# A change to a kernel

A Trainium2 kernel in raw Bass. Each change is traced through the code before it is run; then its result is given, and at the end why.

## The inputs

From the reference program:

~~~python
D_MODEL = 1024
BATCH = 1
SEQ = 512
DEPTH = 2
CTX_LEN = 256
GRID_W = 64
N_POOL_GROUPS = 4
POOL_GROUP = 128
POOL_WIDTH = N_POOL_GROUPS * POOL_GROUP
POOL_WINDOWS = (2, 4, 8, 16)
GLA_HEADS = 4
GLA_DK = 64
GLA_DV = 128
GLA_KW = GLA_HEADS * GLA_DK
GLA_VW = GLA_HEADS * GLA_DV
GATE_RANK = 16
GATE_TAU = 16.0
CHUNK = 64
D_FF = 2816
N_MOD = 9
EPS = 1e-6
OFF_K = 0
OFF_V = OFF_K + GLA_KW
OFF_AF = OFF_V + GLA_VW
OFF_AB = OFF_AF + GATE_RANK
OFF_Q = OFF_AB + GATE_RANK
OFF_R = OFF_Q + GLA_KW
OFF_POOL = OFF_R + GLA_VW
OFF_GP = OFF_POOL + POOL_WIDTH
OFF_GG = OFF_GP + D_MODEL
IN_COLS = OFF_GG + D_MODEL
kernel_name = "hybrid_pool_gla_macaron_dit"
_drawn_inputs = setup_inputs
def setup_inputs(seed: int = 0) -> dict:
    key = jax.random.key(seed)
    ks = jax.random.split(key, 24)
    f32 = jnp.float32
    L = DEPTH
    def nrm(k, shape, fan):
        return jax.random.normal(k, shape, f32) * (fan ** -0.5)
    def near_one(k, shape):
        return 1.0 + 0.02 * jax.random.normal(k, shape, f32)
    def small(k, shape, s):
        return s * jax.random.normal(k, shape, f32)
    return {
        "x": jax.random.normal(ks[0], (BATCH, SEQ, D_MODEL), f32),
        "c": jax.random.normal(ks[1], (BATCH, D_MODEL), f32),
        "ctx": jax.random.normal(ks[2], (BATCH, CTX_LEN, D_MODEL), f32),
        "c_ctx": jax.random.normal(ks[3], (D_MODEL,), f32),
        "w_mod": nrm(ks[4], (L, D_MODEL, N_MOD * D_MODEL), D_MODEL),
        "b_mod": small(ks[5], (L, N_MOD * D_MODEL), 0.02),
        "norm_w": near_one(ks[6], (L, 3, D_MODEL)),
        "ffn1_up": nrm(ks[7], (L, D_MODEL, 2 * D_FF), D_MODEL),
        "ffn1_down": nrm(ks[8], (L, D_FF, D_MODEL), D_FF),
        "w_in": nrm(ks[9], (L, D_MODEL, IN_COLS), D_MODEL),
        "w_af_up": nrm(ks[10], (L, GATE_RANK, GLA_KW), GATE_RANK),
        "b_af": small(ks[11], (L, GLA_KW), 0.1),
        "w_ab_up": nrm(ks[12], (L, GATE_RANK, GLA_KW), GATE_RANK),
        "b_ab": small(ks[13], (L, GLA_KW), 0.1),
        "gla_norm_w": near_one(ks[14], (L, GLA_DV)),
        "pool_w": nrm(ks[15], (L, N_POOL_GROUPS, POOL_GROUP, POOL_GROUP), POOL_GROUP),
        "pool_scale": near_one(ks[16], (L, POOL_WIDTH)),
        "w_br_pool": nrm(ks[17], (L, POOL_WIDTH, D_MODEL), POOL_WIDTH),
        "w_br_gla": nrm(ks[18], (L, GLA_VW, D_MODEL), GLA_VW),
        "w_out": nrm(ks[19], (L, D_MODEL, D_MODEL), D_MODEL),
        "ffn2_up": nrm(ks[20], (L, D_MODEL, 2 * D_FF), D_MODEL),
        "ffn2_down": nrm(ks[21], (L, D_FF, D_MODEL), D_FF),
        "final_norm_w": near_one(ks[22], (D_MODEL,)),
    }
def setup_inputs(seed=0):
    import zlib
    import numpy as np
    out = dict(_drawn_inputs(seed))
    spreads = {}
    factors = {'b_af': 3.124, 'b_ab': 3.597, 'gla_norm_w': 8.0, 'pool_scale': 6.014, 'final_norm_w': 2.82}
    for name, (base, spread) in spreads.items():
        noise = np.random.default_rng([zlib.crc32(name.encode()), seed]).standard_normal(out[name].shape)
        drawn = base * np.exp(spread * noise) if base else spread * noise
        out[name] = __import__('jax').numpy.asarray(drawn.astype(out[name].dtype))
    for name, factor in factors.items():
        out[name] = (out[name] * factor).astype(out[name].dtype)
    return out
~~~

## The kernel

This version passes the check below. Parts that the changes do not touch are left out, as marked.

~~~python
from contextlib import ExitStack
import numpy as np
import concourse.bass as bass
from concourse import mybir
P = 128
D = 1024
SEQ = 512
CTX = 256
NT = SEQ + CTX
DEPTH = 2
GRID_W = 64
GRID_H = SEQ // GRID_W
WINDOWS = (2, 4, 8, 16)
HEADS = 4
DK = 64
DV = 128
KW = HEADS * DK
# ... lines 18 to 37 left out
MODC = N_MOD * DC
# ... lines 39 to 45 left out
JOB_COLS = 2 * 2 * P // BLK
# ... lines 47 to 120 left out
def gla_slot(l, kind, pr=0, i=0):
# ... lines 122 to 140 left out
def build(nc, t):
    plan = make_plan()
    ctx = ExitStack()
    def sem(name):
        return ctx.enter_context(nc.semaphore(name))
    def sb(name, shape, dt=F32):
        return ctx.enter_context(nc.sbuf_tensor(name, shape, dt))
# ... lines 148 to 155 left out
    masks = sb("masks", [P, 2, 2 * P], U8)
# ... lines 157 to 162 left out
    class Layout:
        def __init__(self):
            self.stack, self.n = ExitStack(), 0
        def __call__(self, name, shape, dt=F32):
            return self.stack.enter_context(nc.sbuf_tensor(name, shape, dt))
# ... lines 168 to 214 left out
    qbd = lay("qbd", [P, 2, 2, NT])
# ... lines 216 to 220 left out
    kt = lay("kt", [P, 2, NT])
    att = lay("att", [P, 2, 2 * P])
# ... lines 223 to 249 left out
    ps = ctx.enter_context(nc.psum_tensor("ps", [P, 8 * 512], F32))
    def bank(b, c0=0, n=512):
        return ps[:, 512 * b + c0:512 * b + c0 + n]
    def pair_ps(b, s, part, rows=P):
        t0, n = part
        c = 512 * (3 * b + s) if t0 == 0 else 512 * (3 * b + 2) + CTX * s
        return ps[0:rows, c:c + n]
# ... lines 257 to 320 left out
    s_ready = sem("s_ready")
    att_ready = sem("att_ready")
# ... lines 323 to 338 left out
    dve_step = sem("dve_step")
# ... lines 340 to 357 left out
    def at_least(eng, s, value):
        if not isinstance(value, int) or value > 0:
            eng.wait_ge(s, value)
# ... lines 361 to 363 left out
    def first_mod_ps(j):
        b = FIRST_BANKS[(j - VEC_JOBS) // 2]
        return ps[0:2, 512 * b + 2 * P * (j % 2):512 * b + 2 * P * (j % 2 + 1)]
    class Steps:
        def __init__(self, eng, s):
            self.eng, self.s, self.n = eng, s, 0
        def link(self, ins):
            self.n += 1
            ins.then_inc(self.s, 1)
            self.eng.wait_ge(self.s, self.n)
# ... lines 374 to 387 left out
    def following(ph):
        nxt = plan[plan.index(ph) + 1]
        return nxt, {"proj": 1}.get(nxt["kind"], 2 * nxt["ffn"])
    def norm_parts(nxt):
        before = plan[plan.index(nxt) - 1] if nxt is not plan[0] else nxt
# ... lines 393 to 412 left out
    def fill_ps(j, part):
        return bank((3, 5)[j % 2]) if part[0] == 0 else bank(7 if j == FILL - 1 else (4, 2)[j % 2], 0, CTX)
# ... lines 415 to 423 left out
    def jobs_pending(ph):
        before = plan[plan.index(ph) - 1] if ph is not plan[0] else ph
        return before if before["jobs"] and ph is not plan[0] else None
    def batches_before(ph):
        return sum(1 for p in plan[:plan.index(ph)] if p["jobs"])
# ... lines 429 to 444 left out
                if unit - u0 in UNIT_JOBS:
                    job, g = UNIT_JOBS[unit - u0]
                    if job == "z":
                        z_products(pe, l, p0, g)
                    else:
                        transpose_v(pe, l, p0, g)
                unit += 1
    def z_products(pe, l, p0, g):
        pr, d = g // 2, g % 2
        at_least(pe, misc_free, MISC * l + g)
        pe.wait_ge(pair_free, p0 + 2)
        pe.wait_ge(s_mix, 16 * 4 * (l + 1))
        for t0, c in BOTH:
            mm = nc.tensor.matmul(ps[:, 3072 + t0:3072 + t0 + c], wup[0:2 * RANK, d, pr * P:(pr + 1) * P],
                                  alow[0:2 * RANK, t0:t0 + c], start=True, stop=True)
        mm.then_inc(misc_ready, 1)
    def transpose_v(pe, l, p0, g):
        pe.wait_ge(misc_free, MISC * l + 4 + g)
        pe.wait_ge(pair_free, p0 + 4 + g // 2)
        for b in range(NBLK):
            mm = nc.tensor.transpose(bank(6, b * P, P), vf[:, g % 2, b * P:(b + 1) * P], ident[:])
        mm.then_inc(misc_ready, 1)
    def pool_ps(g):
        return 3 if g % 2 == 0 else 5
    def pool_products(pe, l, p0, g):
        if g == 0:
            pe.wait_ge(fill_free, (FILL - 1) * (l + 1))
        if g == 1:
            pe.wait_ge(pair_free, p0)
        pe.wait_ge(pooled, 4 * l + g + 1)
        pe.wait_ge(s_poolw, 16 * (l + 1))
        pe.wait_ge(misc_free, MISC * l + 8 + max(0, g - 1))
        for t0, c in parts_of("proj", l, "u"):
            mm = nc.tensor.matmul(ps[:, 512 * pool_ps(g) + t0:512 * pool_ps(g) + t0 + c], poolw[:, g, :],
                                  u[:, g, t0:t0 + c], start=True, stop=True)
        mm.then_inc(misc_ready, 1)
    def fill_tensor(pe, l, u0, p0, unit_products):
        gla = gla_tensor(pe, l, p0)
        due = next(gla)
        def between(slot):
            nonlocal due
            while due <= slot:
                due = next(gla, NEVER)
        for j, (what, _, _, _) in enumerate(fill_units()):
            unit = u0 + AHEAD + j
            if j < 2:
                pe.wait_ge(pair_free, p0 + 4 + j)
            else:
                pe.wait_ge(fill_free, (FILL - 1) * l + j - 1)
            outs = [(pt, fill_ps(j, pt)) for pt in parts_of("proj", l, what)]
            mm = unit_products(unit, unit % 2, DC, hhi, hlo, outs, None, lambda slot: between(SLOTS * j + slot))
            mm.then_inc(w_used, 1)
        between(NEVER - 1)
    def o_before(l, pr):
        return 2 * sum(blocks(i) for i in range(l)) + pr * blocks(l)
    def kend(pr):
        return bsum[:, 0:2, :] if pr else kend0
    def kend_bank(pr, i):
        return 1 if pr else (0, 1, 6, 7)[i]
    def gla_tensor(pe, l, p0):
        nb = blocks(l)
        def transpose_kend(pr, i):
            d, half = KEND_ORDER[i]
            pe.wait_ge(kend_ready, 4 * l + 2 * pr + d + 1)
            if pr:
                pe.wait_ge(kpad_ready, 8 * l + 4 * pr + i)
            for b in range(NBLK // 2):
                t0 = (3 * half + b) * P
                mm = nc.tensor.transpose(bank(kend_bank(pr, i), b * P, P), kend(pr)[:, d, t0:t0 + P], ident[:])
            mm.then_inc(kend_t, 1)
        def kv_products(pr, s):
            kv0 = (2 * l + pr) * KV_STEPS
            at_least(pe, kv_used, kv0 + s - 1)
            for d, order in enumerate((FWD, BWD)):
                c = order[s]
                for h in range(2):
                    r = slice(h * DK, (h + 1) * DK)
                    mm = nc.tensor.matmul(bank(s % 2, d * DV, DV)[r], kpad[:, d, c // 2, c % 2, r],
                                          vt[:, c // 2, (2 * pr + h) * DV:(2 * pr + h + 1) * DV], start=True, stop=True)
            mm.then_inc(kv_ready, 1)
        def scores(pr, b):
            ob = o_before(l, pr)
            at_least(pe, att_ready, ob + b - 1)
# ... lines 528 to 535 stand in the diff
            pe.wait_ge(att_ready, ob + b + 1)
            at_least(pe, o_used, ob + b)
            o = bank(0, 0, 2 * P)
            terms = [(o[:, h * P:(h + 1) * P], vt[:, b, (2 * pr + h) * DV:(2 * pr + h + 1) * DV],
                      att[:, b % 2, h * P:(h + 1) * P]) for h in range(2)]
            for half in range(2):
                c = 2 * b + half
                for d, order in enumerate((FWD, BWD)):
                    if c != order[0]:
                        terms.append((o.rearrange("p (h c) -> p h c", h=2)[:, :, half * CHUNK:(half + 1) * CHUNK],
                                      states[:, d, c, :],
                                      qbd[:, d, :, c * CHUNK:(c + 1) * CHUNK]))
            for n, (out, lhsT, rhs) in enumerate(terms):
                mm = nc.tensor.matmul(out, lhsT, rhs, start=(n == 0), stop=(n == len(terms) - 1),
                                      skip_group_check=True)
            mm.then_inc(o_ready, 1)
        def variances(h):
            pe.wait_ge(osq_ready, 4 * l + h + 1)
            for b in range(nb):
                mm = nc.tensor.matmul(bank(1, h * NBLK + b, 1), osq[:, h, b * P:(b + 1) * P], ones[:, 0:1],
                                      start=True, stop=True)
            if h == HEADS - 1:
                mm.then_inc(ovar_ready, 1)
        for i in range(4):
            yield gla_slot(l, "kend", 0, i)
            if i == 0:
                pe.wait_ge(pair_free, p0 + 5)
            if i == 2:
                pe.wait_ge(misc_free, MISC * l + 6)
            transpose_kend(0, i)
        for pr in range(2):
            for s in range(KV_STEPS):
                yield gla_slot(l, "kv", pr, s)
                if s == 0:
                    pe.wait_ge(kpad_ready, 8 * l + 4 * pr + 2)
                    pe.wait_ge(misc_free, MISC * l + 6 + 2 * pr)
                    pe.wait_ge(kpad_zero, l + 1)
                    at_least(pe, o_used, o_before(l, pr))
                if s == 2:
                    pe.wait_ge(kpad_ready, 8 * l + 4 * pr + 4)
                kv_products(pr, s)
                if pr == 0 and s in (2, 3):
                    transpose_v(pe, l, p0, s)
                if s in ((4, 5), (7, 9))[pr]:
                    if pr == 0 and s == 4:
                        pe.wait_ge(misc_free, MISC * l + 8)
                    scores(pr, ((4, 5), (7, 9))[pr].index(s))
            for b in range(nb):
                yield gla_slot(l, "o", pr, b)
                if b == 0:
                    pe.wait_ge(kv_used, (2 * l + pr + 1) * KV_STEPS)
                outputs(pr, b)
                if b + 2 < nb:
                    yield gla_slot(l, "o", pr, b + 0.5)
                    scores(pr, b + 2)
                for i in range(4):
                    if pr == 0 and b <= 1 + i / 2 < b + 1:
                        yield gla_slot(l, "kend", 1, i)
                        transpose_kend(1, i)
                if pr == 1 and b in (2, 3):
                    yield gla_slot(l, "var", 1, b - 2)
                    variances(b - 2)
        for h in (2, 3):
            yield gla_slot(l, "var", 1, h)
            variances(h)
    def onorm_ps(h, buf):
        c = 3072 if h in (0, 3) else 1536 * (1 - buf) + NT * (h - 1)
        return ps[:, c:c + NT]
    def onorm_tensor(pe, l, buf, heads):
        pe.wait_ge(orec_ready, l + 1)
        for h in heads:
            if h == 3:
                pe.wait_ge(oy_ready, 4 * l + 1)
            for b in range(blocks(l)):
                mm = nc.tensor.transpose(onorm_ps(h, buf)[:, b * P:(b + 1) * P],
                                         tok[:, h * NBLK + b:h * NBLK + b + 1].to_broadcast([P, P]), ident[:])
            mm.then_inc(obc_ready, 1)
    def gates_steps(pe, l, p0, buf, unit, slot):
        if unit == 0 and slot in (1, 4, 7, 10):
            pool_products(pe, l, p0, (1, 4, 7, 10).index(slot))
        if unit == 1 and slot == 1:
            pe.wait_ge(misc_free, MISC * (l + 1))
            onorm_tensor(pe, l, buf, (0, 1, 2))
        if unit == 1 and slot == 9:
            onorm_tensor(pe, l, buf, (3,))
    def w_load_count(unit, slot4):
        return 4 * unit + (16 - 4 * slot4)
    def proj_scalar(act, steps, l, u0, p0, split_hi):
        unit = 0
        for n, units in enumerate(proj_pairs()):
            buf = (p0 + n) % 2
            for s, (what, _, _, _) in enumerate(units):
                if unit:
                    split_hi(u0 + unit + 1, (u0 + unit + 1) % 4, (u0 + unit + 1) % 2)
                if what in "ka" and s == len(units) - 1:
                    act.wait_ge(w_used, u0 + unit + 1)
                    act.wait_ge(pair_free, p0 + n)
                    for i, (_, _, m, idx) in enumerate(units):
                        for pt in parts_of("proj", l, what):
                            t0, c = pt
                            dst = alow[0:m, t0:t0 + c] if what == "a" else kq[:, idx, t0:t0 + c]
                            ins = nc.scalar.activation(dst, pair_ps(buf, i, pt, m), ACT.Copy)
                    ins.then_inc(pair_free, 1)
                job, g = UNIT_JOBS.get(unit, ("", 0))
                if job == "z":
                    row = (ROW_BAF, ROW_BAB)[g % 2] + g // 2
                    act.wait_ge(misc_ready, MISC * l + g + 1)
                    at_least(act, b_ready, 4 * l + g)
                    nc.scalar.activation(z[:, 0, :], ps[:, 3072:3072 + NT], ACT.Abs,
                                         bias=vecs[:, l, row:row + 1]).then_inc(z_abs, 1)
                    act.wait_ge(z_abs, 4 * l + g + 1)
                    if g == 0:
                        nc.scalar.preload_act_table_set("natural_log_exp_and_others")
                    steps.link(nc.scalar.activation(z[:, 0, :], z[:, 0, :], ACT.Exp, scale=-1.0))
                    nc.scalar.activation(z[:, 0, :], z[:, 0, :], ACT.Ln, bias=1.0).then_inc(z_log, 1)
                unit += 1
    def gla_scalar(act, steps, l, u0, p0, split_hi):
        nb = blocks(l)
        c = nb * P
        fill, done = fill_units(), 0
        def fill_to(slot):
            nonlocal done
            while done < FILL and SLOTS * (done + 1) + 1 <= slot:
                j = done
                unit = u0 + AHEAD + j + 2
                split_hi(unit, unit % 4, unit % 2)
                what, _, _, idx = fill[j]
                act.wait_ge(w_used, u0 + AHEAD + j + 1)
                if what == "r" and idx == 0:
# ... lines 665 to 678 left out
        def key_factors(pr):
            for d in range(2):
                nc.scalar.activation(kt[:, d, :], bsum[:, 2 * pr + d, :], ACT.Exp, scale=-1.0 / TAU).then_inc(ekt_ready, 1)
        def query_factors(pr):
            for d in range(2):
                for h in range(2):
                    r = slice(h * DK, (h + 1) * DK)
                    ins = nc.scalar.activation(qbd[r, d, h, 0:c], bsum[r, 2 * pr + d, 0:c], ACT.Exp, scale=1.0 / TAU)
                ins.then_inc(eq_ready, 1)
        def pad_kend(pr, i):
            d, half = KEND_ORDER[i]
            act.wait_ge(kend_t, 8 * l + 4 * pr + i + 1)
            src = bank(kend_bank(pr, i), 0, NT // 2).rearrange("p (b n) -> p b n", b=NBLK // 2)
            blk = slice(3 * half, 3 * half + 3)
# ... lines 693 to 708 left out
        for pr in range(2):
            ob = o_before(l, pr)
            for b in range(nb):
# ... lines 712 to 716 left out
                act.wait_ge(o_ready, ob + b + 1)
                nc.scalar.activation(kq[:, pr:pr + 3:2, b * P:(b + 1) * P],
                                     bank(0, 0, 2 * P).rearrange("p (h n) -> p h n", h=2), ACT.Copy).then_inc(o_used, 1)
# ... lines 720 to 722 left out
                if pr == 1 and b == 0:
                    act.wait_ge(o_used, ob)
# ... lines 725 to 734 left out
        src = bank(1, 0, HEADS * NBLK).rearrange("p (h b) -> p h b", h=HEADS)[:, :, 0:nb]
# ... lines 736 to 738 left out
    def gates_ahead_scalar(act, l, split_branch):
        c = blocks(l) * P
        for g in range(4):
            act.wait_ge(misc_ready, MISC * l + 9 + g)
            nc.scalar.activation(yphi[:, g * NT:g * NT + c], ps[:, 512 * pool_ps(g):512 * pool_ps(g) + c], ACT.Copy,
# ... lines 744 to 751 left out
    def proj_vector(dve, steps, l, u0, p0, split_lo):
        nc.vector.memset(wup[:], 0.0).then_inc(set_up, 1)
        unit = 0
        for n, units in enumerate(proj_pairs()):
            buf = (p0 + n) % 2
            for s, (what, _, _, idx) in enumerate(units):
# ... lines 758 to 761 left out
                    scale_queries(dve, l, 0, 0, 1)
                if what in "qv" and s == len(units) - 1:
                    dve.wait_ge(w_used, u0 + unit + 1)
                    dve.wait_ge(pair_free, p0 + n)
                    if what == "v":
                        at_least(dve, misc_ready, MISC * l + 3 + idx)
                    for i, (_, _, m, k) in enumerate(units):
                        for pt in parts_of("proj", l, what):
                            t0, c = pt
                            dst = kq[:, 2 + k, t0:t0 + c] if what == "q" else vf[:, i, t0:t0 + c]
                            ins = nc.vector.tensor_scalar(dst, pair_ps(buf, i, pt), DK ** -0.5 if what == "q" else 1.0,
                                                          None, ALU.mult)
                    ins.then_inc(pair_free, 1)
                job, g = UNIT_JOBS.get(unit, ("", 0))
                if job == "z":
                    d = g % 2
                    row = (ROW_BAF, ROW_BAB)[d] + g // 2
                    dve.wait_ge(z_abs, 4 * l + g + 1)
                    nc.vector.tensor_scalar(z[:, 1, :], ps[:, 3072:3072 + NT], vecs[:, l, row:row + 1], 0.0,
                                            ALU.add, ALU.min).then_inc(misc_free, 1)
                    dve.wait_ge(z_log, 4 * l + g + 1)
                    dve.wait_ge(misc_free, MISC * l + g + 1)
                    steps.link(nc.vector.tensor_tensor(z[:, 1, :], z[:, 1, :], z[:, 0, :], ALU.subtract))
                    if g == 0:
                        dve.wait_ge(s_mix, 16 * 4 * (l + 1))
                    if d == 0:
                        nc.vector.tensor_tensor_scan(bsum[:, g, :], reset[:], z[:, 1, :], 0.0, ALU.mult,
                                                     ALU.add).then_inc(b_ready, 1)
                    else:
                        steps.link(nc.vector.tensor_tensor_scan(z[:, 2, :], reset[:], z[:, 1, :], 0.0, ALU.mult, ALU.add))
                        zc = z[:, 2, :].rearrange("p (n c) -> p n c", c=CHUNK)
                        steps.link(nc.vector.tensor_tensor(
                            z[:, 0, :].rearrange("p (n c) -> p n c", c=CHUNK),
                            zc[:, :, CHUNK - 1:CHUNK].to_broadcast([P, NCH, CHUNK]), zc, ALU.subtract))
                        nc.vector.tensor_tensor(bsum[:, g, :], z[:, 0, :], z[:, 1, :], ALU.add).then_inc(b_ready, 1)
                elif job == "vt":
                    if g == 0:
                        to_end(dve, l, 0)
                    else:
                        scale_kend(dve, l, 0)
                    copy_v(dve, l, g)
                unit += 1
    def copy_v(dve, l, g):
        dve.wait_ge(misc_ready, MISC * l + 5 + g)
        nc.vector.tensor_copy(vt[:, :, g * DV:(g + 1) * DV],
                              bank(6, 0, NT).rearrange("p (b n) -> p b n", b=NBLK)).then_inc(misc_free, 1)
    def to_end(dve, l, pr):
        dve.wait_ge(b_ready, 4 * l + 2 * pr + 2)
        if pr:
            dve.wait_ge(eq_ready, 4 * l + 2)
        for d in range(2):
            b = bsum[:, 2 * pr + d, :].rearrange("p (n c) -> p n c", c=CHUNK)
            e = (CHUNK - 1, 0)[d]
            nc.vector.tensor_tensor(kend(pr)[:, d, :].rearrange("p (n c) -> p n c", c=CHUNK),
                                    b[:, :, e:e + 1].to_broadcast([P, NCH, CHUNK]), b, ALU.subtract).then_inc(d_ready, 1)
    def scale_kend(dve, l, pr):
        for d in range(2):
            dve.wait_ge(eend_ready, 4 * l + 2 * pr + d + 1)
            nc.vector.tensor_tensor(kend(pr)[:, d, :], kq[:, pr, :], kend(pr)[:, d, :], ALU.mult).then_inc(kend_ready, 1)
    def scale_queries(dve, l, pr, d, h):
        c = blocks(l) * P
        dve.wait_ge(eq_ready, 4 * l + 2 * pr + d + 1)
        r = slice(h * DK, (h + 1) * DK)
        ins = nc.vector.tensor_tensor(qbd[r, d, h, 0:c], kq[r, 2 + pr, 0:c], qbd[r, d, h, 0:c], ALU.mult)
        if h:
            ins.then_inc(prep_ready, 1)
    def gla_vector(dve, steps, l, u0, split_lo):
        nb = blocks(l)
        done = 0
        def fill_to(slot):
            nonlocal done
            while done < FILL and SLOTS * (done + 1) + 1 <= slot:
                unit = u0 + AHEAD + done + 2
                split_lo(unit, unit % 4, unit % 2)
                done += 1
        def scale_keys(pr, d):
            dve.wait_ge(ekt_ready, 4 * l + 2 * pr + d + 1)
            nc.vector.tensor_tensor(kt[:, d, :], kq[:, pr, :], kt[:, d, :], ALU.mult)
        def mask_scores(pr, b):
# ... lines 841 to 849 stand in the diff
            if s:
                dve.wait_ge(kv_used, kv0 + s)
            for d, order in enumerate((FWD, BWD)):
                ch, nxt = order[s], order[s + 1]
                kv = bank(s % 2, d * DV, DV)
                if s == 0:
                    ins = nc.vector.tensor_copy(states[:, d, nxt, :], kv)
                else:
                    ins = nc.vector.scalar_tensor_tensor(
                        out=states[:, d, nxt, :], in0=states[:, d, ch, :], scalar=dec[:, d, ch:ch + 1],
                        in1=kv, op0=ALU.mult, op1=ALU.add)
            ins.then_inc(kv_used, 1)
        unit = u0 + AHEAD + 1
        split_lo(unit, unit % 4, unit % 2)
        scale_keys(0, 0)
        scale_queries(dve, l, 0, 1, 0)
        scale_queries(dve, l, 0, 1, 1)
        dve.wait_ge(dec_ready, 2 * l + 1)
        for s in range(KV_STEPS):
            fill_to(gla_slot(l, "kv", 0, s))
            state_step(0, s)
            if s == 1:
                scale_keys(0, 1)
            if s in (2, 3):
                copy_v(dve, l, s)
            if s in (5, 6):
                mask_scores(0, s - 5)
        to_end(dve, l, 1)
        for b in range(2, nb):
            fill_to(gla_slot(l, "o", 0, b - 1.5))
            mask_scores(0, b)
            if b == 2:
                scale_kend(dve, l, 1)
        fill_to(gla_slot(l, "o", 0, nb - 1))
        dve.wait_ge(o_ready, o_before(l, 0) + nb)
        dve.wait_ge(dec_ready, 2 * l + 2)
        for s in range(KV_STEPS):
            fill_to(gla_slot(l, "kv", 1, s))
            state_step(1, s)
            if s in (1, 2):
                scale_keys(1, s - 1)
            if 3 <= s <= 6:
                scale_queries(dve, l, 1, (s - 3) // 2, (s - 3) % 2)
            if s == 8:
                mask_scores(1, 0)
        mask_scores(1, 1)
        for b in range(2, nb):
            fill_to(gla_slot(l, "o", 1, b - 1.5))
            mask_scores(1, b)
        fill_to(gla_slot(l, "var", 1, HEADS - 1))
        dve.wait_ge(ostd_ready, l + 1)
        v = tok[:].rearrange("p (h b) -> p h b", h=HEADS)[:, :, 0:nb]
        nc.vector.reciprocal(v, v).then_inc(orec_ready, 1)
        fill_to(NEVER)
    def gates_ahead_vector(dve, l, buf, split_branch):
        c = blocks(l) * P
        for g in range(4):
            dve.wait_ge(yp_hi, 4 * l + g + 1)
            nc.vector.scalar_tensor_tensor(
                out=yplo[:, g * NT:g * NT + c], in0=ps[:, 512 * pool_ps(g):512 * pool_ps(g) + c],
                scalar=vecs[:, l, ROW_PS + g:ROW_PS + g + 1], in1=yphi[:, g * NT:g * NT + c].bitcast(F32),
                op0=ALU.mult, op1=ALU.subtract).then_inc(misc_free, 1)
        split_branch()
        for h in range(HEADS):
            dve.wait_ge(obc_ready, 4 * l + (1, 3, 3, 4)[h])
            dve.wait_ge(oscaled, 4 * l + h + 1)
            nc.vector.scalar_tensor_tensor(
                out=kq[:, h // 2 + 2 * (h % 2), 0:c], in0=onorm_ps(h, buf)[:, 0:c], scalar=vecs[:, l, ROW_GN:ROW_GN + 1],
                in1=bsum[:, h, 0:c], op0=ALU.mult, op1=ALU.mult).then_inc(oy_ready, 1)
            if h:
                split_output(dve, l, h - 1, c)
        split_output(dve, l, HEADS - 1, c)
    def split_output(dve, l, h, c):
        dve.wait_ge(yghi_ready, 4 * l + h + 1)
        nc.vector.tensor_tensor(yglo[:, h * NT:h * NT + c], kq[:, h // 2 + 2 * (h % 2), 0:c],
                                yghi[:, h * NT:h * NT + c].bitcast(F32), ALU.subtract).then_inc(yg_ready, 1)
    with ctx:
        block = ctx.enter_context(nc.Block())
        @block.sync
        def _(sp):
            wm = [t["w_mod"][l].rearrange("(c p) n -> p c n", p=P) for l in range(DEPTH)]
            def load_mod(job, layer, buf, unit):
                at_least(sp, w_used, unit)
                if isinstance(job, int) and job < START_JOBS + 2:
                    sp.wait_ge(mod_done, START_JOBS)
                else:
                    sp.wait_ge(mod_step, DC * 2 * (job - START_JOBS - 1))
                sp.dma_start(modraw[:, buf], wm[layer][:, :, ds((job - layer * MODJ) * 2 * P, 2 * P)]
                             ).then_inc(mod_loaded[buf], 16)
            def load_unit(unit, slot, src, k, cols=P):
                at_least(sp, lo_split, unit - 3)
                sp.dma_start(wraw[:, slot, 0:k, 0:cols], src).then_inc(w_loaded[slot], 16)
            for l in range(DEPTH):
                for name, row in (("b_mod", ROW_BMOD), ("norm_w", ROW_NORM), ("b_af", ROW_BAF),
                                  ("b_ab", ROW_BAB), ("gla_norm_w", ROW_GN), ("pool_scale", ROW_PS)):
                    src = t[name][l]
                    src = src.rearrange("a (r q) -> (a r) q", q=P) if len(src.shape) == 2 else \
                        src.rearrange("(r q) -> r q", q=P)
                    sp.dma_start(vrow[row:row + src.shape[0], l, :], src).then_inc(s_rows, 16)
            sp.dma_start(vrow[ROW_X1:ROW_X1 + DC, 0, :], t["c"][0].rearrange("(r q) -> r q", q=P)).then_inc(s_rows, 16)
            sp.dma_start(vrow[ROW_X2:ROW_X2 + DC, 0, :], t["c_ctx"].rearrange("(r q) -> r q", q=P)).then_inc(s_rows, 16)
            sp.dma_start(vrow[ROW_X1:ROW_X1 + DC, 1, :], t["final_norm_w"].rearrange("(r q) -> r q", q=P)).then_inc(s_rows, 16)
            for j in FIRST_ORDER:
                sp.dma_start(first_mod_columns(j), wm[0][:, :, j * 2 * P:(j + 1) * 2 * P]).then_inc(first_loaded[j], 16)
            for ph in plan:
                l, kind, u0, j0 = ph["layer"], ph["kind"], ph["unit"], ph["job"]
                f0, fk = THIRDS[ph["third"]]
                up = t["ffn1_up" if ph["ffn"] == 0 else "ffn2_up"][l].rearrange("(c p) n -> p c n", p=P)
                down = t["ffn1_down" if ph["ffn"] == 0 else "ffn2_down"][l].rearrange("(c p) n -> p c n", p=P)
# ... lines 959 to 1012 left out
        def _(pe):
# ... lines 1014 to 1059 left out
            def norm_sum(parts, used, squares):
                blocks_in = [b for pt in parts for b in part_blocks(pt)]
                pe.wait_ge(sq_used, used)
                for j in range(SQ_ADDED - 1, DC):
                    if j >= SQ_ADDED:
                        pe.wait_ge(sq_ready, squares - DC + j + 1)
                    for b in blocks_in:
                        src = (ssq if j < SQ_ADDED else sq[:, j % 2])[:, b * P:(b + 1) * P]
                        mm = nc.tensor.matmul(bank(7, 256 + b, 1), src, ones[:, 0:1],
# ... lines 1069 to 1073 left out
            def norm_spread(n, parts, jobs):
                pe.wait_ge(mod_done, jobs)
                pe.wait_ge(rec_ready, n + 1)
                for pt in parts:
                    for b in part_blocks(pt):
                        mm = nc.tensor.transpose(bank(6, b * P, P), tok[:, b:b + 1].to_broadcast([P, P]), ident[:])
                mm.then_inc(bc_ready, 1)
            def mod_sums(ph):
                n0, n1 = jobs_of(ph)
                pe.wait_ge(mod_reduced, n1 - START_JOBS)
                at = plan.index(ph) % 2, n0 - ph["job"], n1 - ph["job"]
                for q in range(P // BLK):
                    mm = nc.tensor.matmul(bank(6, 0, 4 * (n1 - n0))[BLK * q:BLK * (q + 1)], fold[:],
                                          mred[:, at[0], at[1]:at[2], q:JOB_COLS:P // BLK], start=True, stop=True)
# ... lines 1088 to 1090 left out
            for l in range(DEPTH):
                mm = nc.tensor.transpose(bank(7, l * P, ROWS[l]), vrow[0:ROWS[l], l, :], ident[0:ROWS[l], 0:ROWS[l]])
# ... lines 1093 to 1095 left out
            for j in range(DC):
                at_least(pe, xt_used, j - 1)
                for b in range(NBLK):
                    mm = nc.tensor.transpose(bank(2 * (j % 2), b * P, P), xrow[:, b, j * P:(j + 1) * P], ident[:])
# ... lines 1100 to 1111 left out
            def transpose_first_mod(i):
                pe.wait_ge(first_row, i + 1)
                for b in range(4 * i, 4 * i + 4):
                    mm = nc.tensor.transpose(bank(5, 2 * b, 2), mod_row[0:2, b * P:(b + 1) * P], ident[0:2, 0:2])
                mm.then_inc(first_t, 1)
            def first_sums(i):
                pe.wait_ge(first_step, 2 * DC * (i + 1))
                for j in (2 * i, 2 * i + 1):
                    for c in range(2):
                        for h in range(2):
                            mm = nc.tensor.matmul(bank(5, P + 4 * j + 2 * c + h, 1), first_acc[:, j, c, h * P:(h + 1) * P],
# ... lines 1123 to 1129 left out
            for b in range(NBLK):
                mm = nc.tensor.transpose(bank(6, b * P, P), tok[:, b:b + 1].to_broadcast([P, P]), ident[:])
# ... lines 1132 to 1150 left out
            def products_ahead(ph, s, part, kk):
# ... lines 1152 to 1154 left out
                o = bank(3 * (p % 2) + s % 2, 0, n)
                first = part is ph["ahead"][0]
                if first:
                    at_least(pe, pair_free, p - 1)
# ... lines 1159 to 1180 left out
            for n_ph, ph in enumerate(plan):
# ... lines 1182 to 1190 left out
                for a, b, jobs in segments(ph):
                    def body(i, jobs=jobs):
                        for h in range(2):
                            pair, buf = p0 + 2 * i + h, (p0 + h) % 2
                            at_least(pe, pair_free, pair - 1)
# ... lines 1196 to 1236 left out
            for j in range(DC):
                pe.wait_ge(ht_ready, h_base(3 * DEPTH) + j + 1)
                at_least(pe, out_row, j - 1)
                for b in range(XBLK):
                    mm = nc.tensor.transpose(bank(j % 2, b * P, P), htmp[:, j % 2, b * P:(b + 1) * P], ident[:])
                mm.then_inc(out_t, 1)
        @block.scalar
        def _(act):
            steps = Steps(act, act_step)
            def split_hi(unit, slot4, slot2, used=None):
                act.wait_ge(w_loaded[slot4], w_load_count(unit, slot4))
                at_least(act, w_used, unit - 1 if used is None else used)
# ... lines 1249 to 1269 left out
            def tail(ph):
# ... lines 1271 to 1276 left out
                nxt = plan[plan.index(ph) + 1]
# ... lines 1278 to 1292 left out
            def squares(n, j, parts):
                at_least(act, sq_used, SQ_ADDED * n + j - 1)
# ... lines 1295 to 1297 left out
            def root(n, parts):
                act.wait_ge(var_ready, n + 1)
                b, nb = parts[0][0] // P, sum(pt[1] for pt in parts) // P
                nc.scalar.activation(tok[:, b:b + nb], bank(7, 256 + b, nb), ACT.Sqrt, bias=eps[:, 0:1],
# ... lines 1302 to 1325 left out
            for j in range(DC):
                act.wait_ge(xt_ready, j + 1)
                nc.scalar.activation(x[:, j * NT:(j + 1) * NT], bank(2 * (j % 2), 0, NT), ACT.Copy).then_inc(xt_used, 1)
# ... lines 1329 to 1336 left out
            for n_ph, ph in enumerate(plan):
# ... lines 1338 to 1340 left out
                if kind == "proj":
                    proj_scalar(act, steps, l, u0, p0, split_hi)
                    gla_scalar(act, steps, l, u0, p0, split_hi)
# ... lines 1344 to 1391 left out
            for j in range(DC):
                act.wait_ge(out_t, j + 1)
                nc.scalar.activation(orow[:, :, j * P:(j + 1) * P], bank(j % 2).rearrange("p (b n) -> p b n", b=XBLK),
                                     ACT.Copy).then_inc(out_row, 1)
        @block.vector
        def _(dve):
            steps = Steps(dve, dve_step)
# ... lines 1399 to 1402 left out
            def mod_accumulate(job, buf, ks):
                if ks[0] == 0:
                    dve.wait_ge(mod_loaded[buf], 8 * job + (16 - 8 * buf - 8 * START_JOBS))
                for k in ks:
                    for c in range(2):
# ... lines 1408 to 1410 left out
                        else:
                            dve.wait_ge(mod_step, 2 * DC * (job - START_JOBS) + 2 * k - 1 + c)
                            ins = nc.vector.scalar_tensor_tensor(
# ... lines 1414 to 1417 left out
            def mod_reduce(ph, job, buf, i, h):
# ... lines 1419 to 1421 left out
                at = JOB_COLS * (8 * (plan.index(ph) % 2) + h)
                nc.vector.tensor_reduce(mred[:].rearrange("p a j n -> p (a j n)")[:, ds(2 * JOB_COLS * i + at, JOB_COLS)],
                                        htmp[:, 0, 0:4 * P].rearrange("p (j n) -> p j n", n=BLK),
                                        mybir.AxisListType.X, ALU.add).then_inc(mod_reduced, 1)
            def mod_finish(ph):
# ... lines 1427 to 1429 left out
                sums = bank(6, 0, 4 * (n1 - n0)).rearrange("p (j c h) -> p j c h", c=2, h=2)
                row = ROW_BMOD + 2 * (n0 - layer * MODJ)
                for c in range(2):
                    at = c * DEPTH * MODC + 2 * n0
                    ins = nc.vector.tensor_tensor(
                        modv[:, at:at + 2 * (n1 - n0)].rearrange("p (j h) -> p j h", h=2), sums[:, :, c, :],
# ... lines 1436 to 1441 left out
            def first_accumulate(i):
# ... lines 1443 to 1445 left out
                for k in range(DC):
                    if i == 1 and k == DC // 2:
                        reciprocals(0, BOTH)
                    for c in range(2):
# ... lines 1450 to 1453 left out
                        else:
                            dve.wait_ge(first_step, 2 * DC * i + 2 * k - 1 + c)
                            ins = nc.vector.scalar_tensor_tensor(out=acc, in0=columns[:, :, k, :], scalar=scalar, in1=acc,
                                                                 op0=ALU.mult, op1=ALU.add)
                        ins.then_inc(first_step, 1)
            def first_modulation():
                first_accumulate(0)
                first_accumulate(1)
                for i in range(2):
                    dve.wait_ge(mod_sum, 4 * i + 4)
                    nc.vector.tensor_copy(mod_row[0:2, 4 * i * P:4 * (i + 1) * P],
                                          ps[0:2, 512 * FIRST_BANKS[i]:512 * (FIRST_BANKS[i] + 1)]
# ... lines 1466 to 1471 left out
                for e in range(2):
                    at = e * DEPTH * MODC
                    nc.vector.tensor_tensor(
                        modv[:, at:at + n].rearrange("p (j h) -> p j h", h=2),
                        bank(5, P, 2 * n).rearrange("p (j c h) -> p j c h", c=2, h=2)[:, :, e, :],
                        vecs[:, 0, ROW_BMOD:ROW_BMOD + n].rearrange("p (j h) -> p j h", h=2), ALU.add)
                    ins = nc.vector.tensor_tensor(
                        modv[:, at + n:at + 2 * START_JOBS],
                        bank(5, 0, 2 * n).rearrange("p (n c) -> p n c", c=2)[:, :, e],
                        vecs[:, 0, ROW_BMOD + n:ROW_BMOD + 2 * START_JOBS], ALU.add)
                ins.then_inc(mod_done, START_JOBS)
            def amplitudes(l, which):
                dve.wait_ge(mod_done, mod_needed(l, 3 * which + 2))
                for e in range(2):
                    sc = e * DEPTH * MODC + l * MODC + (3 * which + 1) * DC
                    steps.link(nc.vector.scalar_tensor_tensor(
# ... lines 1488 to 1514 left out
            def norm_chunk(ph, i):
                nxt, which = following(ph)
                norm_step(i, 3 * nxt["layer"] + which, nxt["layer"], which, norm_parts(nxt), h_row,
                          ps[:, 3072:3072 + NT])
# ... lines 1519 to 1524 left out
            def update_ahead(ph, s, half):
# ... lines 1526 to 1532 left out
                nc.vector.scalar_tensor_tensor(
                    out=x[:, n * NT + t0:n * NT + t0 + m], in0=bank(3 * (p % 2) + s % 2, 0, m),
# ... lines 1535 to 1569 left out
            steps.link(nc.vector.tensor_tensor(fold[:], ident[:, 0:BLK], ident[:, BLK:2 * BLK], ALU.add))
            for q in (2, 3):
                steps.link(nc.vector.tensor_tensor(fold[:], fold[:], ident[:, BLK * q:BLK * (q + 1)], ALU.add))
            dve.wait_ge(vec_t, 1)
            for l in range(DEPTH):
                ins = nc.vector.tensor_copy(vecs[:, l, 0:ROWS[l]], bank(7, l * P, ROWS[l]))
# ... lines 1576 to 1578 left out
            nc.vector.tensor_copy(masks[:].rearrange("p d n -> p (d n)"), mrow[:])
# ... lines 1580 to 1583 left out
            for i in range(2 * DC + 1):
                norm_step(i, 0, 0, 0, BOTH, h_row, ps[:, 3072:3072 + NT])
            for n_ph, ph in enumerate(plan):
# ... lines 1587 to 1589 left out
                if kind == "proj":
                    proj_vector(dve, steps, l, u0, p0, split_lo)
                    gla_vector(dve, steps, l, u0, split_lo)
                    continue
                def make_gates(kind=kind, l=l, ph=ph):
                    w = {"out": 5}.get(kind, 2 + 6 * ph["ffn"])
                    dve.wait_ge(mod_done, mod_needed(l, w + 1))
                    for e in range(2):
                        g0 = e * DEPTH * MODC + l * MODC + w * DC
                        steps.link(nc.vector.tensor_scalar(gate[:, e * DC:(e + 1) * DC], modv[:, g0:g0 + DC],
# ... lines 1600 to 1605 left out
                for a, b, jobs in segments(ph):
                    def body(i, jobs=jobs):
                        for h in range(2):
# ... lines 1609 to 1626 left out
                            if kind == "up":
                                dve.wait_ge(silu_done, s0 + 2 * i + h + 1)
                                at_least(dve, m_ready, m0 + 2 * i + h - 1)
                                for pt in parts:
                                    ins = nc.vector.tensor_tensor(mtmp[:, h, pt[0]:pt[0] + pt[1]], pair_ps(buf, 1, pt),
# ... lines 1632 to 1637 left out
                            elif kind in ("down", "out"):
                                dve.wait_ge(w_used, unit + 2)
                                for s in range(2):
                                    n = 4 * i + 2 * h + s
                                    for t0, m in parts:
                                        e = cond_of((t0, m))
                                        ins = nc.vector.scalar_tensor_tensor(
# ... lines 1645 to 1650 left out
                            else:
                                dve.wait_ge(w_used, unit + 2)
                                dve.wait_ge(pair_free, pair)
                                for s in range(2):
                                    for t0, m in parts:
                                        v = mf[:, s, ds(i * NT + t0, m)]
                                        ins = nc.vector.tensor_tensor(v, pair_ps(buf, s, (t0, m)), v, ALU.mult)
# ... lines 1658 to 1670 left out
            for j in range(DC):
                at_least(dve, out_t, j - 1)
                nc.vector.scalar_tensor_tensor(out=htmp[:, j % 2, 0:SEQ], in0=x[:, j * NT:j * NT + SEQ],
                                               scalar=vecs[:, 1, ROW_X1 + j:ROW_X1 + j + 1], in1=ps[:, 3072:3072 + SEQ],
                                               op0=ALU.mult, op1=ALU.mult).then_inc(ht_ready, 1)
        @block.gpsimd
        def _(pool):
            steps = Steps(pool, pool_step)
            def add_squares(j, parts, squares, used):
                t0, c = parts[0][0], sum(pt[1] for pt in parts)
                pool.wait_ge(sq_ready, squares)
                at_least(pool, sq_used, used - 1)
                nc.gpsimd.tensor_tensor(ssq[:, t0:t0 + c], ssq[:, t0:t0 + c], sq[:, j % 2, t0:t0 + c],
                                        ALU.add).then_inc(sq_used, 1)
            def odd_chunks(a, parts):
                for i in range(1, 2 * DC, 2):
                    e, j = divmod(i, DC)
                    t0, m = parts[e]
                    col = slice(j * NT + t0, j * NT + t0 + m)
# ... lines 1690 to 1693 left out
            def windows(n, w, rows):
# ... lines 1695 to 1697 left out
                while k < w:
                    m = n + w - 2 * k
                    steps.link(nc.gpsimd.tensor_tensor(view(1 - i, 0, m), view(i, 0, m), view(i, k, k + m), ALU.add))
                    i, k = 1 - i, 2 * k
                return view(i, 0, n), view(1 - i, 0, n)
            def pad_edges(n, w, rows):
                v = padded[0][:, 0:rows * (n + w)].rearrange("p (r c) -> p r c", c=n + w)
                steps.link(nc.gpsimd.memset(v[:, :, 0:w // 2], 0.0))
                steps.link(nc.gpsimd.memset(v[:, :, n + w // 2:n + w], 0.0))
                return v[:, :, w // 2:n + w // 2]
            def pool_groups(l, p0):
                pool.wait_ge(s_mix, 16 * 4 * (l + 1))
                pool.wait_ge(misc_ready, MISC * l + 8)
                for g, w in enumerate(WINDOWS):
                    pool.wait_ge(fill_free, (FILL - 1) * l + g + 1)
                    src = u[:, g, :]
                    if w // 2 >= GRID_H:
                        rows, n = 1, SEQ // 2
                        steps.link(nc.gpsimd.tensor_tensor(racc[:, 0:n], src[:, 0:n], src[:, n:2 * n], ALU.add))
                        while n > GRID_W:
                            n //= 2
                            steps.link(nc.gpsimd.tensor_tensor(racc[:, 0:n], racc[:, 0:n], racc[:, n:2 * n], ALU.add))
                    else:
                        rows = GRID_H
                        steps.link(nc.gpsimd.tensor_copy(racc[:, 0:GRID_W], src[:, 0:GRID_W]))
                        steps.link(nc.gpsimd.tensor_tensor(racc[:, GRID_W:], src[:, GRID_W:SEQ],
                                                           src[:, 0:SEQ - GRID_W], ALU.add))
                        for o in range(-(w // 2), w // 2):
                            if o not in (-1, 0):
                                a, b = max(0, -o) * GRID_W, (GRID_H - max(0, o)) * GRID_W
                                steps.link(nc.gpsimd.tensor_tensor(racc[:, a:b], racc[:, a:b],
                                                                   src[:, a + o * GRID_W:b + o * GRID_W], ALU.add))
                    inner = pad_edges(GRID_W, w, rows)
                    steps.link(nc.gpsimd.tensor_tensor(
# ... lines 1732 to 1734 left out
                    steps.link(nc.gpsimd.tensor_tensor(
# ... lines 1736 to 1739 left out
                    ins = nc.gpsimd.tensor_tensor(tokens, free, tokens, ALU.subtract)
                    if l < DEPTH - 1:
                        steps.link(ins)
                        inner = pad_edges(CTX, w, 1)
                        steps.link(nc.gpsimd.tensor_copy(inner, src[:, None, SEQ:NT]))
                        sums, free = windows(CTX, w, 1)
                        half = GRID_W // 2
                        for a, b, rec in ((0, half, recs[:, g, None, GRID_H:GRID_H + half]),
# ... lines 1748 to 1750 left out
                            steps.link(nc.gpsimd.tensor_tensor(free[:, :, a:b], sums[:, :, a:b], rec, ALU.mult))
                        ins = nc.gpsimd.tensor_tensor(src[:, None, SEQ:NT], free, src[:, None, SEQ:NT], ALU.subtract)
                    ins.then_inc(pooled, 1)
                    pool.wait_ge(pooled, 4 * l + g + 1)
            def clear_squares(n):
                at_least(pool, var_ready, n)
                steps.link(nc.gpsimd.memset(ssq[:], 0.0))
# ... lines 1758 to 1761 left out
            for ph in plan:
                l, kind, u0, p0 = ph["layer"], ph["kind"], ph["unit"], ph["pair"]
                if kind == "proj":
                    if l == 0:
                        steps.link(nc.gpsimd.memset(att[:], 0.0))
                    pool.wait_ge(misc_ready, MISC * l + 4)
                    pool.wait_ge(b_ready, 4 * (l + 1))
                    steps.link(nc.gpsimd.memset(qbd[DK:P, :, 0, :], 0.0))
                    nc.gpsimd.memset(qbd[0:DK, :, 1, :], 0.0).then_inc(qbd_zero, 1)
                    pool.wait_ge(qbd_zero, l + 1)
                    steps.link(nc.gpsimd.memset(kpad[CHUNK:P, :, :, 0, :], 0.0))
# ... lines 1773 to 1829 left out
~~~

## The check

Each version is built for the chip and then run in the instruction-level simulator with its race detector on. The run must end, and the outputs must be finite and agree with the reference within bounds. A version can fail by a data race, a semaphore race, a deadlock, NaN or inf, wrong values, a read of memory that it has not written, or a refusal by the build. The simulator fills memory that was never written with NaN and refuses most reads of bytes that still belong to an earlier tile.

## Change 1, to the kernel above

~~~diff
--- before.py
+++ after.py
@@ -528,8 +528,10 @@
             if b == 0:
                 pe.wait_ge(prep_ready, 4 * l + 2 * pr + 2)
             for d in range(2):
-                mm = nc.tensor.matmul(bank(6 + b % 2, d * 2 * P, 2 * P), kt[:, d, b * P:(b + 1) * P],
-                                      qbd[:, d, :, b * P:(b + 1) * P], start=True, stop=True)
+                for h in range(2):
+                    r = slice(h * DK, (h + 1) * DK)
+                    mm = nc.tensor.matmul(bank(6 + h, (2 * (b % 2) + d) * P, P), kt[r, d, b * P:(b + 1) * P],
+                                          qbd[r, d, h, b * P:(b + 1) * P], start=True, stop=True)
             mm.then_inc(s_ready, 1)
         def outputs(pr, b):
             ob = o_before(l, pr)
@@ -841,9 +843,14 @@
             ob = o_before(l, pr)
             dve.wait_ge(s_ready, ob + b + 1)
             at_least(dve, o_ready, ob + b - 1)
-            steps.link(nc.vector.copy_predicated(att[:, b % 2, :], masks[:, 0, :], bank(6 + b % 2, 0, 2 * P)))
-            nc.vector.copy_predicated(att[:, b % 2, :], masks[:, 1, :],
-                                      bank(6 + b % 2, 2 * P, 2 * P)).then_inc(att_ready, 1)
+            by_head = lambda v: v.rearrange("p (h n) -> p h n", h=2)
+            for d in range(2):
+                at = (2 * (b % 2) + d) * P
+                ins = nc.vector.copy_predicated(by_head(att[:, b % 2, :]), by_head(masks[:, d, :]),
+                                                by_head(ps[:, 3072:4096])[:, :, at:at + P])
+                if d == 0:
+                    steps.link(ins)
+            ins.then_inc(att_ready, 1)
         def state_step(pr, s):
             kv0 = (2 * l + pr) * KV_STEPS
             dve.wait_ge(kv_ready, kv0 + s + 1)
~~~

### Trace

**Step 1. The diff in order.**
- Hunk 1, `scores(pr, b)`: each direction `d` had one K=128, N=256 matmul into `bank(6 + b % 2, d * 2 * P, 2 * P)`. It now has two K=64, N=128 matmuls, one per head, into `bank(6 + h, (2 * (b % 2) + d) * P, P)`. It touches banks 6 and 7, `kt` and `qbd`. `s_ready` is still raised once.
- Hunk 2, `mask_scores(pr, b)`: the two predicated copies now read `ps[:, 3072:4096]` viewed as two heads of 512 columns, taking columns `at:at + P`. `att`, `masks`, `dve_step` and `att_ready` are touched, with one link and one increment as before.

**Step 2. Do the products give the same values?** `qbd` is [P, 2, 2, NT]. The Pool queue clears `qbd[DK:P, :, 0, :]` and `qbd[0:DK, :, 1, :]`. The old K=128 contraction for head 0 therefore added only zeros from rows 64 to 127. The new one contracts rows 0:64 for h=0 and 64:128 for h=1, which are the nonzero rows. Both operands share `r`, so they start at partition 0 or 64. Output is [128 keys, 128 queries]. Values agree.

**Step 3. Do writer and reader addresses agree?** For b=0, d=0, h=0 the writer uses bank 6 columns 0:128, and h=1 uses bank 7 columns 0:128. With d=1 they are 128:256 of each. For b=1 they are 256:384 and 384:512. b=2 returns to 0:256. The reader has `at = (2 * (b % 2) + d) * P`, and head h begins at 3072 + 512h, which is bank 6 + h. They match. `by_head` of `att` and of `masks[:, d, :]` gives [P, 2, 128], the same shape as the PSUM view. The old copy put head h in columns h*128 of `att`, and so does this one. Only one tensor input of the copy is data in PSUM; the mask is in SBUF.

**Step 4. Can the two row tiles clash with each other?** The K=64 products occupy different row groups and may run concurrently. The Trainium skill's PSUM page says that TensorE writes from different row tiles into one bank and quadrant collide. Here row tile 0 always writes bank 6 and row tile 64 always writes bank 7, for both `d` and for every `b`. This pair stays apart. Every product has `start=True, stop=True`, so clearing bits across the bank loses no pending sum. Matmuls complete in program order, so the increment on d=1, h=1 covers all four.

**Step 5. Earlier tenants of banks 6 and 7.** `transpose_v` for s=2 and s=3 writes 768 columns from bank 6. `scores(0, 0)` at s=4 comes after `pe.wait_ge(misc_free, MISC * l + 8)`, which needs all four `copy_v`. The `kend` transposes for i=2, 3 sit in banks 6 and 7; `kpad_ready` at `8 * l + 4` is waited for at s=2. Block 0 may now use bank 7 too, and both waits precede it.

**Step 6. What does bank sharing between adjacent blocks do?** Before, block b had bank 6 + b%2 to itself and block b+1 had the other. Now both blocks have columns in both banks. The question is whether PE writes of block b+1 are ordered after DVE reads of block b. The wait in `scores` is `at_least(pe, att_ready, ob + b - 1)`, which means masks through b-2 are finished. It says nothing of mask b-1.

First blocks, l=0, pr=0, ob=0. At s=4 PE issues `kv_products(0, 4)` and `scores(0, 0)`. At s=5 it issues `kv_products(0, 5)`, needing `kv_used` >= 4, then `scores(0, 1)`, whose wait is on value 0 and is skipped. DVE at s=5 runs `state_step(0, 5)` after `kv_ready` reaches 6, then `mask_scores(0, 0)` on `s_ready` >= 1. Nothing connects `mask_scores(0, 0)` to `scores(0, 1)` in either direction: the mask needs only scores 0, and scores 1 needs no mask. PE writes bank 6 and 7 columns 256:512 while DVE may read columns 0:256 of the same banks.

**Step 7. A middle trip.** After `outputs(0, 0)`, which waits `att_ready` >= 1, PE issues `scores(0, 2)`, needing `att_ready` >= 1. DVE `mask_scores(0, 1)` needs `s_ready` >= 2; its `o_ready` wait is on 0 and falls away. These waits leave mask 1 and `scores(0, 2)` unordered, but PE's wait on `kv_used` before `outputs(0, 0)` covers mask 1, which DVE issues at s=6. For later b, `scores(b + 2)` follows `att_ready >= ob + b + 1` only, and mask b+1 needs only scores b+1 and output b-1. The write goes to columns 0:256 and the read to 256:512 for b=2, in banks 6 and 7 alike. In the old layout, the write was in bank 6 and the read in bank 7.

**Step 8. Last trip and pr=1.** With nb=6, `scores(pr, 5)` follows `outputs(pr, 3)`, which proves mask 3, while mask 4 is open. At pr=1, `scores(1, 1)` follows `kv_products(1, 9)`, which needs state steps through 7. DVE performs `state_step(1, 8)` and then `mask_scores(1, 0)`, again unordered with it. For l=1, `o_before` adds the first layer's counts to every value and the gap stays one block.

**Step 9. Is this harmful with disjoint columns?** Bytes never overlap: two halves alternate with `b % 2`, and reuse at distance two is closed by `att_ready`. But the skill's PSUM page says that TensorE writing and VectorE reading one bank and quadrant collide even at disjoint columns, with wrong reads and an error raised, and it gives bank and quadrant as the unit to guard. Both operands cover all 128 partitions, so every quadrant is shared. No visible wait separates them. Lines 525 to 529 are printed and have nothing bearing on mask b-1: `at_least(pe, att_ready, ob + b - 1)` and the `b == 0` wait on `prep_ready`. The latter waits for query preparation, which for pr=0 precedes mask 0.

**Step 10. Remaining places.** The reuse of `att[:, b % 2, :]` is guarded by `o_ready` >= ob + b - 1, unchanged. `steps.link` on d=0 orders the two predicated copies, whose masks write the same `att` buffer. No new semaphore count or cycle arises: each call still raises `s_ready` and `att_ready` once. The last fill's context part uses bank 7, as before; block 5 (or 3) was already the last to use it.

**Step 11. Weighing.** Values, addresses, counts and operand forms hold. The fault met first is the bank sharing: `scores(0, 1)` against `mask_scores(0, 0)`, and then `scores(b + 2)` against mask b+1 in later blocks. The missing order is independent of schedule, and in the steady loop both sides become ready close together. The forecast is a PSUM bank conflict between TensorE writes and VectorE reads in banks 6 and 7, reported as a race. The remaining chance of a pass is that the detector compares bytes alone, or that the streams never meet in time.

Verdict before the run: it fails with a data race (chance of passing: 10 in 100).

### Result

The version failed with a data race.

~~~text
PsumBankConflict: PSUM bank conflict (core 0): DVE READ(ps) and the earlier PE WRITE(ps) both use PSUM bank 6, partitions 0-31, and nothing orders them: the earlier instruction is PE instruction #3917 and engine DVE is only synchronized with PE instructions through #3914.
Prior Instruction I-5292 :  PE Matmult out=[dt.float32@ps_set+3456:[[4096, 128], [1, 128]]] in=[dt.float32@qbd_set+1664:[[3072, 64], [1, 128]], dt.float32@kt_set+896:[[1536, 64], [1, 128]]] start_tensor_calc=True stop_tensor_calc=True tile_size=(64, 128) tile_position=(0, 0) 
Current Instruction I-18509 : DVE CopyPredicated wait:S[s_ready]>=1 out=[dt.float32@att_set:[[512, 128], [1, 256]]] in=[dt.uint8@masks_set:[[512, 128], [1, 256]], dt.float32@ps_set+3072:[[4096, 128], [512, 2], [1, 128]]]  update:S[dve_step]++1
~~~

## Trying a fix

Step 6 found it: PE's write at `ps` 3456 is `scores(0, 1)`, d=1, h=0; DVE's read at 3072, `s_ready` >= 1, is `mask_scores(0, 0)`. Both use bank 6. Since each block now fills both banks, `scores` has to wait for mask b-1, keeping the head split.

~~~diff
--- before.py
+++ after.py
@@ -525,5 +525,5 @@
         def scores(pr, b):
             ob = o_before(l, pr)
-            at_least(pe, att_ready, ob + b - 1)
+            at_least(pe, att_ready, ob + b)
             if b == 0:
                 pe.wait_ge(prep_ready, 4 * l + 2 * pr + 2)
~~~

`att_ready` at `ob + b` proves mask b-1, so no score write meets an earlier mask's read in banks 6 and 7. The new risk is deadlock: mask b-1 needs scores b-1 and output b-3, both issued earlier, and `mask_scores(0, 0)` follows `kv_products(0, 5)`, issued before `scores(0, 1)`. The fills and the left-out Activation lines between them likely keep slot order too. A second, hidden bank conflict remains possible but unlikely. Chance of passing: 88 in 100.

The patched version passed the check.

The run confirms that `at_least(pe, att_ready, ob + b)` removes the conflict, brings no deadlock and uncovers no second fault; the patched version was not run on a chip. It cures the fault and keeps the split by head. It gives up the overlap of `scores` for one block with the mask of the block before. The forecast's remark on fills and Activation lines was a guess at left-out code. No printed place needs the same mend.

## Why change 1 failed

The unit to order between two engines in PSUM is bank and quadrant, not bytes. The rule is in the message and the Trainium skill's PSUM page, which measures this collision at disjoint columns. The old layout, `bank(6 + b % 2, ...)`, kept adjacent blocks in different banks, so the same wait sufficed. A chip would be harmed whenever the accesses overlap in time (not run).

The trace in hindsight. The forecast was right. Steps 6 and 9 decided it: step 6 named the pair in the message, and step 9 supplied the bank and quadrant rule. The result settles step 11's doubt that "the detector compares bytes alone": it reports disjoint columns of one bank. The failing run showed the first pair alone; the later ones of steps 7 and 8, `scores(0, 2)` against mask 1 apart, were open by the same printed wait, and the patched version, which passed, closes them too. Step 10's remark on the last fill in bank 7 rests on `gla_slot` and `FILL`, whose definitions are left out, so the printed lines do not prove it.

To carry over. When a change moves double-buffered PSUM data from one bank per buffer to columns of shared banks, recheck every wait that lets one buffer be written while the other is read, by bank and quadrant and not by bytes.
